# Placement, in the TensorE stream, of the moves of chosen experts into quarter layout during the first chunk's routing

A Trainium2 kernel in raw Bass, reviewed for correctness before it was run.

## The reference

~~~python
import jax, jax.numpy as jnp
from jax import lax
import numpy as np
D_MODEL = 1024
BATCH = 1
SEQ = 1024
DEPTH = 1
D_MIX = D_MODEL
RET_HEADS = 4
RET_QK_DIM = 64
RET_V_DIM = 128
RET_QK = RET_HEADS * RET_QK_DIM
RET_WIDTH = RET_HEADS * RET_V_DIM
GDN_HEADS = 4
GDN_HEAD_DIM = 128
GDN_WIDTH = GDN_HEADS * GDN_HEAD_DIM
CONV_K = 4
CONV_CH = 3 * GDN_WIDTH
CHUNK = 128
ROPE_BASE = 10000.0
NORM_EPS = 1e-6
PEER_HEADS = 8
PEER_KEYS = 128
PEER_EXPERTS = PEER_KEYS * PEER_KEYS
PEER_QDIM = 256
PEER_HALF = PEER_QDIM // 2
PEER_TOPK = 16
PEER_BLOCK = 128
SPLITS = (RET_QK, RET_QK, RET_WIDTH, RET_WIDTH, GDN_WIDTH, GDN_WIDTH, GDN_WIDTH, GDN_WIDTH, GDN_HEADS, GDN_HEADS)
IN_COLS = sum(SPLITS)
kernel_name = 'hybrid_retention_gdn_peer'
def _rmsnorm(x, w):
    xf = x.astype(jnp.float32)
    y = xf * lax.rsqrt(jnp.mean(xf * xf, axis=-1, keepdims=True) + NORM_EPS)
    return (y * w.astype(jnp.float32)).astype(x.dtype)
def _heads(t, n_heads):
    b, t_len, _ = t.shape
    return t.reshape(b, t_len, n_heads, -1).transpose(0, 2, 1, 3)
def _rope(t):
    t_len, d = t.shape[-2], t.shape[-1]
    half = d // 2
    inv = ROPE_BASE ** (-jnp.arange(half, dtype=jnp.float32) / half)
    ang = jnp.arange(t_len, dtype=jnp.float32)[:, None] * inv[None, :]
    cos, sin = jnp.cos(ang), jnp.sin(ang)
    t1, t2 = t[..., :half], t[..., half:]
    return jnp.concatenate([t1 * cos - t2 * sin, t1 * sin + t2 * cos], axis=-1)
def _retention(q, k, v):
    b, h, t_len, dk = q.shape
    n = t_len // CHUNK
    lg = jnp.log1p(-jnp.exp2(-5.0 - jnp.arange(h, dtype=jnp.float32)))
    k = k * (dk ** -0.5)
    q = q.reshape(b, h, n, CHUNK, dk)
    k = k.reshape(b, h, n, CHUNK, dk)
    v = v.reshape(b, h, n, CHUNK, -1)
    idx = jnp.arange(CHUNK, dtype=jnp.float32)
    diff = idx[:, None] - idx[None, :]
    decay = jnp.where(diff >= 0, jnp.exp(lg[:, None, None] * jnp.maximum(diff, 0.0)), 0.0)
    scores = jnp.einsum('bhnid,bhnjd->bhnij', q, k) * decay[None, :, None]
    intra = jnp.einsum('bhnij,bhnje->bhnie', scores, v)
    k_dec = k * jnp.exp(lg[:, None] * (CHUNK - 1.0 - idx))[None, :, None, :, None]
    chunk_kv = jnp.einsum('bhncd,bhnce->nbhde', k_dec, v)
    chunk_decay = jnp.exp(lg * CHUNK)[None, :, None, None]
    def step(state, kv):
        return state * chunk_decay + kv, state
    _, s_prev = lax.scan(step, jnp.zeros_like(chunk_kv[0]), chunk_kv)
    q_dec = q * jnp.exp(lg[:, None] * (idx + 1.0))[None, :, None, :, None]
    inter = jnp.einsum('bhncd,nbhde->bhnce', q_dec, s_prev)
    return (intra + inter).reshape(b, h, t_len, -1)
def _gated_delta_rule(q, k, v, g, beta):
    b, h, t_len, dk = q.shape
    dv = v.shape[-1]
    n = t_len // CHUNK
    q = (q * (dk ** -0.5)).reshape(b, h, n, CHUNK, dk)
    k = k.reshape(b, h, n, CHUNK, dk)
    v = v.reshape(b, h, n, CHUNK, dv)
    g = g.reshape(b, h, n, CHUNK)
    beta = beta.reshape(b, h, n, CHUNK)
    gc = jnp.cumsum(g, axis=-1)
    causal = jnp.tril(jnp.ones((CHUNK, CHUNK), dtype=bool))
    strict = jnp.tril(jnp.ones((CHUNK, CHUNK), dtype=bool), -1)
    gdiff = gc[..., :, None] - gc[..., None, :]
    lmask = jnp.where(causal, jnp.exp(jnp.where(causal, gdiff, 0.0)), 0.0)
    kb = k * beta[..., None]
    kkt = jnp.einsum('bhnid,bhnjd->bhnij', kb, k) * lmask
    m = jnp.eye(CHUNK, dtype=kkt.dtype) + jnp.where(strict, kkt, 0.0)
    rhs = jnp.concatenate([v * beta[..., None], kb * jnp.exp(gc)[..., None]], axis=-1)
    sol = lax.linalg.triangular_solve(m, rhs, left_side=True, lower=True, unit_diagonal=True)
    u, w = sol[..., :dv], sol[..., dv:]
    attn = jnp.einsum('bhnid,bhnjd->bhnij', q, k) * lmask
    q_dec = q * jnp.exp(gc)[..., None]
    glast = gc[..., -1:]
    k_st = k * jnp.exp(glast - gc)[..., None]
    dec = jnp.exp(glast[..., 0])
    xs = tuple(jnp.moveaxis(t, 2, 0) for t in (q_dec, attn, u, w, k_st, dec))
    def step(state, inp):
        qd, at, uc, wc, ks, dc = inp
        v_new = uc - jnp.einsum('bhcd,bhde->bhce', wc, state)
        o = jnp.einsum('bhcd,bhde->bhce', qd, state) + jnp.einsum('bhij,bhje->bhie', at, v_new)
        state = state * dc[..., None, None] + jnp.einsum('bhcd,bhce->bhde', ks, v_new)
        return state, o
    s0 = jnp.zeros((b, h, dk, dv), dtype=q.dtype)
    _, o = lax.scan(step, s0, xs)
    return jnp.moveaxis(o, 0, 2).reshape(b, h, t_len, dv)
def _causal_short_conv(x, w):
    ch = x.shape[-1]
    return lax.conv_general_dilated(x, w[:, None, :], window_strides=(1,), padding=[(CONV_K - 1, 0)],
                                    dimension_numbers=('NWC', 'WIO', 'NWC'), feature_group_count=ch)
def _peer(h, wq, sub_keys, u_tab, v_tab):
    b, t_len, d = h.shape
    hb = h.reshape(-1, PEER_BLOCK, d)
    def block(xb):
        q = (xb @ wq).reshape(PEER_BLOCK, PEER_HEADS, 2, PEER_HALF)
        s = jnp.einsum('thpd,hpkd->thpk', q, sub_keys).astype(jnp.float32)
        s1, i1 = lax.top_k(s[:, :, 0], PEER_TOPK)
        s2, i2 = lax.top_k(s[:, :, 1], PEER_TOPK)
        cand = (s1[..., :, None] + s2[..., None, :]).reshape(PEER_BLOCK, PEER_HEADS, -1)
        cid = (i1[..., :, None] * PEER_KEYS + i2[..., None, :]).reshape(PEER_BLOCK, PEER_HEADS, -1)
        best, pos = lax.top_k(cand, PEER_TOPK)
        ids = jnp.take_along_axis(cid, pos, axis=-1).reshape(PEER_BLOCK, -1)
        gate = jax.nn.softmax(best, axis=-1).reshape(PEER_BLOCK, -1)
        act = jax.nn.gelu(jnp.einsum('tkd,td->tk', u_tab[ids], xb).astype(jnp.float32), approximate=False)
        return jnp.einsum('tk,tkd->td', (gate * act).astype(xb.dtype), v_tab[ids])
    return lax.map(block, hb).reshape(b, t_len, d)
def setup_inputs(seed: int = 0) -> dict:
    key = jax.random.key(seed)
    ks = jax.random.split(key, 16)
    f32 = jnp.float32
    def nrm(k, shape, scale):
        return jax.random.normal(k, shape, f32) * scale
    x = nrm(ks[0], (BATCH, SEQ, D_MODEL), 1.0)
    ln1_w = 1.0 + nrm(ks[1], (DEPTH, D_MODEL), 0.02)
    w_in = nrm(ks[2], (DEPTH, D_MODEL, IN_COLS), D_MODEL ** -0.5)
    ret_norm_w = 1.0 + nrm(ks[3], (DEPTH, RET_WIDTH), 0.02)
    conv_w = nrm(ks[4], (DEPTH, CONV_K, CONV_CH), CONV_K ** -0.5)
    A_log = jnp.log(jax.random.uniform(ks[5], (DEPTH, GDN_HEADS), f32, 1.0, 16.0))
    dt = jnp.exp(jax.random.uniform(ks[6], (DEPTH, GDN_HEADS), f32, np.log(1e-3), np.log(1e-1)))
    dt_bias = dt + jnp.log(-jnp.expm1(-dt))
    gdn_norm_w = 1.0 + nrm(ks[7], (DEPTH, GDN_HEAD_DIM), 0.02)
    w_out = nrm(ks[8], (DEPTH, D_MIX, D_MODEL), D_MIX ** -0.5)
    ln2_w = 1.0 + nrm(ks[9], (DEPTH, D_MODEL), 0.02)
    peer_wq = nrm(ks[10], (DEPTH, D_MODEL, PEER_HEADS * PEER_QDIM), D_MODEL ** -0.5)
    peer_keys = nrm(ks[11], (DEPTH, PEER_HEADS, 2, PEER_KEYS, PEER_HALF), PEER_HALF ** -0.5)
    peer_u = nrm(ks[12], (DEPTH, PEER_EXPERTS, D_MODEL), D_MODEL ** -0.5)
    peer_v = nrm(ks[13], (DEPTH, PEER_EXPERTS, D_MODEL), PEER_HEADS ** -0.5)
    lnf_w = 1.0 + nrm(ks[14], (D_MODEL,), 0.02)
    return {'x': x, 'ln1_w': ln1_w, 'w_in': w_in, 'ret_norm_w': ret_norm_w, 'conv_w': conv_w,
            'A_log': A_log, 'dt_bias': dt_bias, 'gdn_norm_w': gdn_norm_w, 'w_out': w_out,
            'ln2_w': ln2_w, 'peer_wq': peer_wq, 'peer_keys': peer_keys, 'peer_u': peer_u,
            'peer_v': peer_v, 'lnf_w': lnf_w}
def reference(x, ln1_w, w_in, ret_norm_w, conv_w, A_log, dt_bias, gdn_norm_w, w_out,
              ln2_w, peer_wq, peer_keys, peer_u, peer_v, lnf_w):
    f32 = jnp.float32
    offsets = [int(o) for o in np.cumsum(SPLITS)[:-1]]
    for l in range(DEPTH):
        h = _rmsnorm(x, ln1_w[l])
        proj = (h @ w_in[l]).astype(f32)
        rq, rk, rv, rg, gq, gk, gv, gz, ga, gb = jnp.split(proj, offsets, axis=-1)
        q_r = _rope(_heads(rq, RET_HEADS))
        k_r = _rope(_heads(rk, RET_HEADS))
        o_r = _retention(q_r, k_r, _heads(rv, RET_HEADS))
        mu = jnp.mean(o_r, axis=-1, keepdims=True)
        var = jnp.mean(jnp.square(o_r - mu), axis=-1, keepdims=True)
        o_r = ((o_r - mu) * lax.rsqrt(var + NORM_EPS)).transpose(0, 2, 1, 3).reshape(x.shape[0], x.shape[1], RET_WIDTH)
        y_r = o_r * ret_norm_w[l].astype(f32) * jax.nn.silu(rg)
        qkv = jax.nn.silu(_causal_short_conv(jnp.concatenate([gq, gk, gv], axis=-1), conv_w[l].astype(f32)))
        cq, ck, cv = jnp.split(qkv, 3, axis=-1)
        q_g = _heads(cq, GDN_HEADS)
        k_g = _heads(ck, GDN_HEADS)
        q_g = q_g * lax.rsqrt(jnp.sum(q_g * q_g, axis=-1, keepdims=True) + NORM_EPS)
        k_g = k_g * lax.rsqrt(jnp.sum(k_g * k_g, axis=-1, keepdims=True) + NORM_EPS)
        g_dec = -jnp.exp(A_log[l].astype(f32)) * jax.nn.softplus(ga + dt_bias[l].astype(f32))
        beta = jax.nn.sigmoid(gb)
        o_g = _gated_delta_rule(q_g, k_g, _heads(cv, GDN_HEADS),
                                g_dec.transpose(0, 2, 1), beta.transpose(0, 2, 1))
        o_g = _rmsnorm(o_g.transpose(0, 2, 1, 3), gdn_norm_w[l].astype(f32))
        y_g = o_g.reshape(x.shape[0], x.shape[1], GDN_WIDTH) * jax.nn.silu(gz)
        mixed = jnp.concatenate([y_r, y_g], axis=-1).astype(x.dtype)
        x = x + mixed @ w_out[l]
        h2 = _rmsnorm(x, ln2_w[l])
        x = x + _peer(h2, peer_wq[l], peer_keys[l], peer_u[l], peer_v[l])
    return _rmsnorm(x, lnf_w)
_drawn_inputs = setup_inputs
def setup_inputs(seed=0):
    import zlib
    import numpy as np
    out = dict(_drawn_inputs(seed))
    spreads = {}
    factors = {'ret_norm_w': 43.566, 'gdn_norm_w': 40.732, 'lnf_w': 23.71, 'ln2_w': 17.854}
    for name, (base, spread) in spreads.items():
        noise = np.random.default_rng([zlib.crc32(name.encode()), seed]).standard_normal(out[name].shape)
        drawn = base * np.exp(spread * noise) if base else spread * noise
        out[name] = __import__('jax').numpy.asarray(drawn.astype(out[name].dtype))
    for name, factor in factors.items():
        out[name] = (out[name] * factor).astype(out[name].dtype)
    return out
~~~

## The kernel before

This version passed the check below.

Parts that the change does not touch are left out, as marked.

~~~python
from contextlib import ExitStack
import concourse.bass as bass
import numpy as np
from concourse import mybir
ALU = mybir.AluOpType
ACT = mybir.ActivationFunctionType
AX = mybir.AxisListType.X
F32 = mybir.dt.float32
U32 = mybir.dt.uint32
P = 128
D = 1024
KT = D // P
SEQ = 1024
NCH = SEQ // P
H = 4
DV = 128
EPS = 1e-6
WB = 256
IN_BLOCKS, OUT_BLOCKS, Q_BLOCKS = 14, 4, 8
BLOCKS = IN_BLOCKS + OUT_BLOCKS + Q_BLOCKS
PH, TOPK, KEYS = 8, 16, 128
SLOTS = PH * TOPK
QUADS = SLOTS // 4
TURNS = 2 * QUADS
STEPS = NCH * TURNS
LAG = 1
FINISH, ROOT, STORE, SUMS_FREE = 3, 5, 8, 8
SPREAD = {54: (1, 0, 0), 56: (1, 0, 1), 58: (1, 0, 2), 60: (1, 0, 3), 2: (0, 1, 0), 4: (0, 1, 1), 6: (0, 1, 2), 8: (0, 1, 3)}
TAKEN = 2
HELD = {"NT": ("kT", "qk", "beta_row", "vT"), "attn": ("beta_row", "vT"), "ret_norm": ("Q3", "R3", "P4")}
SLOW = {"E": 1, "kst": 2, "vb": 2, "weighed": 2, "NT": 3, "attn": 3}
SEARCH_END = 0.95
EARLY_MIX = ("kk", "ss", "kT", "qk", "beta_row", "vT", "T1")
RING = 10
DIAGS = 6
DOTS = 16
LEVELS = 7
LOWEST = -3.0e38
CANDS = 4 * TOPK + (TOPK - 4) * 4
MASKS = LEVELS - 1
TAB = 1 + 1 + 1 + MASKS + H
BANKS = 6
KIND = ["start", "alone"] + ["first", "second"] * ((NCH - 2) // 2)
JOINT = (2, 3, 4, 5, 6, 7)
TOGETHER = ("x2", "qT", "scores")
def key(n):
    return KIND[n] + "'" * (n in JOINT)
GROUPS = [[(0, 1), (1, 2), (2, 4), (4, PH)] if n == 0 else [(0, 2), (2, 4), (4, PH)]
          for n in range(NCH)]
EARLY = ["w0", "w1"] + [f"uv{i}" for i in (8, 9, 0, 1, 2, 3, 4, 5, 6, 7)]
BUFFER = [EARLY[k % len(EARLY)] for k in range(BLOCKS)]
IN_NAMES = ("gk", "gq", "gv", "rqk", "rv", "rg", "gz")
LATE_NAMES, LATE_EVENTS = IN_NAMES[3:], ("qk_in", "vr_in", "gR_in", "gG_in")
AHEAD = {"start": (0,), "alone": (0,), "first": (0, 1), "second": ()}
# ... lines 55 to 116 left out
KINDS = tuple(dict.fromkeys(key(n) for n in range(NCH)))
USES = {kind: uses_of(kind) for kind in KINDS}
NUSES = {kind: len(USES[kind]) for kind in KINDS}
def started(per, n):
    return sum(per[key(m)] for m in range(n))
ALL_USES = [(n, *u) for n in range(NCH) for u in USES[key(n)]]
PLACE = {(n, u[0]): started(NUSES, n) + i for n in range(NCH) for i, u in enumerate(USES[key(n)])}
def last_fills():
    places = []
    for n, kind in enumerate(KIND):
        if kind == "start":
            places += [None if name in LATE_NAMES else PLACE[n, name] for name in IN_NAMES] + [None, None]
# ... lines 129 to 135 left out
LAST_FILL = last_fills()
# ... lines 137 to 141 left out
LAST_EARLY = {i: max((k for k, b in enumerate(BUFFER) if b == f"uv{i}"), default=None) for i in range(RING)}
FILL = {4: 4, 5: 2, 7: 8, 8: 2, **{mark: 4 for mark in range(9, 21)}, 21: 3, 22: 3, 23: 10}
FIRST_Q = IN_BLOCKS + OUT_BLOCKS
# ... lines 145 to 151 left out
MIXED = ([2, 2.3, 1.7, 1, 1.6, 1.2, 2, 1.5]
         + [1.2, 0.8, 0.7, 0.8, 1.3, 0.8, 1.2, 0.8, 0.7, 0.8, 0.5, 0.8] + [0.6, 0.8, 1.4, 0.6])
PIECES = {key(n): MIXED + [1.15] * 4 + [0.8, 0.8, 0.8] + [1.15] * 4 for n in range(NCH)}
# ... lines 155 to 157 left out
STAGES = [("route", -1, -1), ("mix", 0, -3), ("route", 0, 13), ("mix", 1, 40), ("route", 1, 66), ("mix", 2, 86),
# ... lines 159 to 167 left out
ROUTES = route_spans()
def length(n):
    return ROUTES[n][1] - ROUTES[n][0]
def lead(n):
    if n < 2:
        return 1
    return (20 if n - 1 in JOINT else 30) / length(n - 1)
class Stream:
    def __init__(self, peer_turn, parts=1, known=lambda step: True):
# ... lines 177 to 200 left out
def build(nc, x, w, w_ab, keysT, uv_tab, cols, rows, head_rows, tables, rope, qdec, small, out):
    with ExitStack() as ctx:
        def sb(name, shape, dt=F32):
            return ctx.enter_context(nc.sbuf_tensor(name, [P, *shape], dt))
        def sem(name):
            return ctx.enter_context(nc.semaphore(name))
# ... lines 207 to 268 left out
        row = lambda i, dt=F32: area[:, i, :].bitcast(dt).rearrange("p (z s) -> p z s", z=2)
        top_v, top_if, best = piece(0, 16), piece(1, 16), piece(2, PH)
        sel, pos_f = row(3), row(4)
        top_i, pos2, pos = piece(5, 16, U32), row(6, U32), row(7, U32)[:, 0, :]
# ... lines 273 to 285 left out
        bank = [ctx.enter_context(nc.psum_tensor(f"bank{i}", [P, 512], F32)) for i in range(BANKS + 2)]
# ... lines 287 to 298 left out
        S = {e: sem(e) for e in per_chunk}
# ... lines 300 to 314 left out
        N_FIRST, N_CONST, N_LATE = 2, 5, 4
# ... lines 316 to 331 left out
        def chosen(n, g):
            return sum(len(groups) for groups in GROUPS[0:n]) + g + 1
        def group_of(n, turn):
            return next((g for g, (a, _) in enumerate(GROUPS[n]) if a * TOPK // 4 == turn), None)
        def spread_before(n, half, i=0):
            return spread_made, 8 * n + 4 * half + i
# ... lines 338 to 429 left out
        def _(pe):
# ... lines 431 to 469 left out
            def spread(n, part, i):
                j, z = divmod(i, 2)
                free, freed = queue.pop(next(k for k, (_, e) in enumerate(queue) if e is None or e[0] not in HELD))
                if freed is not None:
                    pe.wait_ge(*event(*freed))
# ... lines 475 to 483 left out
            def take(n, name):
                u = used[0]
                assert ALL_USES[u][:2] == (n, name), (ALL_USES[u], n, name)
                used[0] += 1
                able = [i for i, (_, e) in enumerate(queue) if e is None or e[1] != n or name not in HELD.get(e[0], ())]
                at_ = able[0]
                if name in EARLY_MIX:
# ... lines 491 to 574 left out
            def scores_of(n, name, tiles, b=None):
                b = take(n, name) if b is None else b
                for i, t in enumerate(tiles):
                    last = mm(b[:, P * i:P * i + P], qT[:, t, :], keys_sb[:, t, :], start=True, stop=True)
                given(last)
# ... lines 580 to 605 left out
            def inputs(c, at):
# ... lines 607 to 625 left out
                for a, src in zip(c.ahead, projected):
                    pe.wait_ge(*event("hT", n + a, 1))
                    if n > 0:
                        gate_product(a, src)
                        at(first + 0.7 * (a + 1) / length(n - 1))
                products, done = 14 * len(projected), [0]
                if n > 0:
                    first += 0.7 * len(projected) / length(n - 1)
                def between():
                    done[0] += 1
# ... lines 636 to 657 left out
                pe.wait_ge(*event("sq", n))
                b = take(n, "ss")
                for i in range(H):
                    last = mm(b[:, i:i + 1], norms[:, i, :], ones[:, 0:1], start=True, stop=True)
                given(last)
                turn()
                transposes(n, "kT", lambda i: conv[:, 4 + i, :], 4)
                by_head(n, "qk", conv[:, 4:8, :], conv[:, 0:4, :])
                turn()
                pe.wait_ge(*event("beta_k", n))
                all_rows(n, "beta_row", TT[:, :, :])
                pe.wait_ge(*event("silu_conv", n, 2))
                transposes(n, "vT", lambda i: conv[:, 8 + i, :], 4)
                turn()
                turn()
                turn()
                def ret_transposes():
                    pe.wait_ge(*event("rot", n))
                    transposes(n, "retT",
                               lambda i: ret_rot[:, 2 * i:2 * i + 2, :, :].rearrange("p a z d -> p (a z d)"), 4)
                def ret_scores():
                    pe.wait_ge(*event("ret_qd", n))
                    b = take(n, "ret_s")
                    for h in range(H):
                        last = mm(b[:, P * h:P * h + P], retT[:, 2 + h // 2, :], ret_qz[:, h, :], start=True, stop=True)
                    given(last)
                def ret_out():
                    pe.wait_ge(*event("ret_s", n))
                    pe.wait_ge(*event("vr_in", n))
                    follows(pe, "ret_state", n)
                    b = take(n, "ret_out")
                    for h in range(H):
                        last = mm(b[:, P * h:P * h + P], ret_s[:, h, :], v_r[c.set][:, h, :], start=True, stop=(n == 0))
                        if n > 0:
                            last = mm(b[:, P * h:P * h + P], ret_qd[:, h, :], state_r[:, h // 2, :], start=False, stop=True)
                    given(last)
                    b = take(n, "ret_kv")
                    for h in range(H):
                        p0 = 64 * (h % 2)
                        last = mm(b[p0:p0 + 64, P * (h // 2):P * (h // 2) + P], ret_kd[:, h, :], v_r[c.set][:, h, :],
                                  start=True, stop=True)
                    given(last)
                between = {1: ret_transposes, 2: ret_scores, 3: ret_out}
                if n == 0:
                    between = {level + 1: step for level, step in between.items()}
                pe.wait_ge(*event("T_init", n))
                transposes(n, "T1", lambda h: TT[:, h, :], H)
                turn()
                for i in range(1, LEVELS):
                    pe.wait_ge(*(event("inv_TT", n, 0) if i == 1 else event("inv_T", n, i - 2)))
                    if i == LEVELS - 1:
                        b = take(n, f"P{i}")
                        for h in range(H):
                            last = mm(b[64:128, P * h:P * h + 64], NT[0:64, h, 64:128], T[0:64, h, 0:64], start=True, stop=True)
                        given(last)
                        turn()
                        pe.wait_ge(*event("inv_P", n, i - 1))
                        pe.wait_ge(*event("inv_TT", n, i - 1))
                        b = take(n, f"R{i}")
                        for h in range(H):
                            last = mm(b[0:64, P * h + 64:P * h + 128], Pm[64:128, h, 0:64], TT[64:128, h, 64:128],
                                      start=True, stop=True)
                        given(last)
                        turn()
                        continue
                    by_head(n, f"P{i}", NT, T)
                    if i in between:
                        between[i]()
                    turn()
                    pe.wait_ge(*event("inv_P", n, i - 1))
                    pe.wait_ge(*event("inv_TT", n, i - 1))
                    by_head(n, f"Q{i}", TT, Pm)
                    by_head(n, f"R{i}", Pm, TT)
                    turn()
                def mixed_transposes(j):
                    transposes(n, f"mT{j}", lambda i: rowbuf[:, P * (4 * j + i):P * (4 * j + i) + P], 4)
                if n == 0:
                    pe.wait_ge(*event("ret_mixed", n))
                    mixed_transposes(0)
                pe.wait_ge(*event("inv_TT", n, LEVELS - 1))
                if n > 0:
                    pe.wait_ge(*event("kbe", n))
                    by_head(n, "wT", kbe, TT)
                turn()
                if n > 0:
                    pe.wait_ge(*event("wT", n))
                    follows(pe, "gdn_state", n)
                b = take(n, "vnew")
                for h in range(H):
                    last = mm(b[:, P * h:P * h + P], TT[:, h, :], vb[:, h, :], start=True, stop=(n == 0))
                    if n > 0:
                        last = mm(b[:, P * h:P * h + P], wT[:, h, :], state_g[:, h, :], start=False, stop=True)
                given(last)
                turn()
                pe.wait_ge(*event("vnew", n))
                if n > 0:
                    pe.wait_ge(*event("qd", n))
                b = take(n, "gdn_out")
                for h in range(H):
                    if n > 0:
                        mm(b[:, P * h:P * h + P], qdT[:, h, :], state_g[:, h, :], start=True, stop=False)
                    last = mm(b[:, P * h:P * h + P], attnT[:, h, :], vnew[:, h, :], start=(n == 0), stop=True)
                given(last)
                by_head(n, "gdn_kv", kst, vnew)
                turn()
                pe.wait_ge(*event("mixed", n))
                if n == 0:
                    mixed_transposes(1)
                    for _ in range(OUT_BLOCKS * KT // 2):
                        next(late)
                    for _ in range(5):
                        turn()
                else:
                    pe.wait_ge(*event("ret_mixed", n))
                    for j in range(2):
                        mixed_transposes(j)
                    turn()
                    if key(n) == "first'":
                        return
                    pe.wait_ge(*event("mT", n, 1))
                    if c.joint:
                        out_and_first_queries(n, turn)
                        return
                    for j in range(2):
                        project(n, f"out{j}", rows_product, [actT], turn)
                    turn()
                turn()
                for j in range(2):
                    pe.wait_ge(*event("x2", n, j))
                    transposes(n, f"h2T{j}", lambda i: acc[n % 2][:, P * (4 * j + i):P * (4 * j + i) + P], 4)
                turn()
                pe.wait_ge(*event("h2T", n, 1))
                if n == 0:
                    pe.wait_ge(late_in, 16 * N_LATE)
                if n == 0:
                    given(cols_product(take(n, "q0a"), 0, weight_block(), actT))
                    pe.wait_ge(*event("first_q", n))
                    scores_of(n, "s0a", (0, 1))
                    for _ in range(4):
                        turn()
                    return
                project(n, "q0", cols_product, [actT], turn)
                next_queries(n, 1, turn)
            def out_and_first_queries(n, turn):
                for j in range(2):
                    project(n, f"out{j}", rows_product, [actT, actT_ahead], turn, ("-", ""))
                turn()
                turn()
                for m, mark in ((n - 1, "-"), (n, "")):
                    for j in range(2):
                        pe.wait_ge(*event("x2", m, j))
                        transposes(n, f"h2T{j}" + mark, lambda i: acc[m % 2][:, P * (4 * j + i):P * (4 * j + i) + P], 4)
                    turn()
                pe.wait_ge(*event("h2T", n, 1))
                project(n, "q0", cols_product, [actT, actT_ahead], turn, ("-", ""))
                normed_rows(n, "-")
                next_joint_queries(n, 1, turn)
            def normed_rows(n, mark="", src=actT):
                for part in range(2):
                    b, t0 = take(n, f"rows{part}" + mark), 64 * part
                    for k in range(4):
                        for z in range(2):
                            last = mm(b[64 * z:64 * z + 64, P * k:P * k + P], src[:, 4 * z + k, t0:t0 + 64],
                                      ident, start=True, stop=True)
                    given(last)
            def to_quarters(n, g):
                a, z = GROUPS[n][g]
                mine, quads = slice(TOPK * a, TOPK * z), TOPK // 4 * (z - a)
                free, freed = queue.pop(next(k for k, (_, e) in enumerate(queue) if e is None or e[0] not in HELD))
                if freed is not None:
                    pe.wait_ge(*event(*freed))
                queue.append((free, ("weighed", n, g)))
                bank_of[n, f"chosen{g}"] = free
                pe.wait_ge(chosen_rows, chosen(n, g))
                for j in range(4):
                    into = free[:, 2 * quads * j:2 * quads * j + 2 * quads].rearrange("p (w k) -> p w k", w=2)
                    for q in range(4):
                        made = mm(into[32 * q:32 * q + 32, :, :], ident[:, 32 * j:32 * j + 32],
                                  sel[:, :, mine].rearrange("p w (k q) -> p q w k", q=4)[:, q, :, :], start=True, stop=True)
                made.then_inc(moved, 1)
            def nothing():
                pass
            def rest_of_queries(at):
                given(cols_product(take(0, "q0b"), 0, weight_block(), actT))
                pe.wait_ge(*event("qT", 0, 0))
                scores_of(0, "s0b", (2, 3))
                normed_rows(0)
                for i in range(4):
                    spread(0, 0, i)
                at(0.12)
                for j, f in ((1, 0.2), (2, 0.3), (3, 0.35)):
                    project(0, f"q{j}", cols_product, [actT], nothing)
                    sub_scores(0, (j,))
                    at(f)
            def route(n, move):
                waiting = [(SEARCH_END * z / PH + (-0.01 if n == 0 else 0.4 / length(n)), g) for g, (_, z) in enumerate(GROUPS[n])
                           ] if n >= 0 else []
                def at(f):
                    while waiting and waiting[0][0] <= f:
                        place, g = waiting.pop(0)
                        move(place)
                        to_quarters(n, g)
                    move(f)
                if n == 0:
                    rest_of_queries(at)
                elif key(n) == "first'":
                    steps = iter(range(1, 9))
                    for j in (2, 3):
                        next_joint_queries(n + 1, j, lambda: at(next(steps) / length(n)))
                    at(9 / length(n))
                    banks = [take(n + 1, "s3" + mark) for mark in ("-", "")]
                    for a in range(2):
                        joint_scores(n + a, 3, banks[a])
                elif n in JOINT:
                    normed_rows(n, "", actT_ahead)
                elif n > 0:
                    steps = iter(range(1, 5))
                    for j in (2, 3):
                        next_queries(n, j, lambda: at(next(steps) / length(n)))
                    at(5 / length(n))
                    sub_scores(n, (3,))
                    normed_rows(n)
                if n == 0:
                    inputs(Chunk(1), lambda f: at(0.15 + 0.85 * f))
                elif n + 1 < NCH and KIND[n + 1] != "second":
                    inputs(Chunk(n + 1), at)
                at(1)
            chunks(upto, route, mix)
            assert used[0] == len(ALL_USES) and blk[0] == 2 * len(LAST_FILL)
        @block.scalar
        def _(act):
            A = nc.scalar.activation
            def peer_turn(step):
                if step < STEPS:
                    n, turn = divmod(step, TURNS)
                    half, quad = divmod(turn, QUADS)
                    if group_of(n, turn) is not None:
                        act.wait_ge(weighed, chosen(n, group_of(n, turn)))
                    for j in range(2):
                        made = A(gated[:, step % 2, j, :], stack, ACT.Copy,
                                 scale=gate[n % 2][:, 2 * half + j, quad:quad + 1])
                    made.then_inc(S["gated"], 1)
                    act.wait_ge(u_used, 2 * step + 2)
                    d0 = 2 * step % DOTS
                    A(gelu[:, step % 2, :], dots[:, d0:d0 + 2], ACT.Gelu).then_inc(S["gelu"], 1)
                    if 2 * step >= DIAGS:
                        act.wait_ge(v_used, step - DIAGS // 2 + 1)
                    act.wait_ge(S["gated"], step + 1)
                    act.wait_ge(S["gelu"], step + 1)
                    for j in range(2):
                        made = A(diag[:, (2 * step + j) % DIAGS, :], gated[:, step % 2, j, :], ACT.Copy,
                                 scale=gelu[:, step % 2, j:j + 1])
                    made.then_inc(diag_made, 1)
                n, turn = divmod(step, TURNS)
                if (turn - TAKEN) in SPREAD and step < STEPS:
                    later, part, i = SPREAD[turn - TAKEN]
                    if n + later < NCH:
                        spread_out(n + later, part, i)
                if step > QUADS and turn % QUADS in (FINISH, ROOT, STORE):
                    {FINISH: finish, ROOT: root_of_half, STORE: store}[turn % QUADS](*divmod(step // QUADS - 1, 2))
            def spread_out(n, part, i):
                j, z = divmod(i, 2)
                act.wait_ge(*spread_before(n, part, i + 1))
                if n > 0:
                    act.wait_ge(u_used, 2 * (TURNS * n - QUADS * (1 - part)))
                A(h2[part][:, j, 512 * z:512 * z + 512], bank_of[n, f"rep{4 * part + i}"][:, :], ACT.Copy).then_inc(S["rep"], 1)
            def finish(n, part):
                act.wait_ge(v_used, TURNS * n + QUADS * (part + 1))
                if n > 0 or part > 0:
                    act.wait_ge(y_stored[1 - part], 64 * (n + part))
                A(y_half[:, :], sums[n][part][:, :], ACT.Square, scale=D ** -0.5, accum_out=st[:, 58:59]).then_inc(S["yss"], 1)
            def root_of_half(n, part):
                act.wait_ge(*event("y_sum", n, part))
                A(st[:, 60:61], st[:, 59:60], ACT.Sqrt, bias=eps_col[:, 0:1]).then_inc(S["sqrt_y"], 1)
            def store(n, part):
                act.wait_ge(*event("y_out", n, part))
                for j in range(2):
                    for z in range(2):
                        o, t0 = 64 * j + 32 * z, 64 * part + 32 * j
                        act.dma_start(out[n][t0:t0 + 32, 512 * z:512 * z + 512], y_half[o:o + 32, :]).then_inc(y_stored[part], 16)
            upto = Stream(peer_turn)
            def heads(ap):
                return ap[:, :].rearrange("p (h t) -> p h t", t=P)
            def put(name, use, dst, c, f=ACT.Copy, **kw):
                A(dst, heads(filled(act, use, c)), f, **kw).then_inc(S[name], 1)
            def columns(name, use, dst, scale, c):
                b = filled(act, use, c)
                for i in range(4):
                    last = A(dst(i), b[:, P * i:P * i + P], ACT.Copy, scale=scale(i))
                last.then_inc(S[name], 1)
            def inputs(c, at):
                n, ahead = c.n, c.ahead
                at(0.14 * lead(n))
                if n == 0:
                    act.wait_ge(start_up, 3)
                    A(st[:, 84:85], eps_col[:, 0:1], ACT.Sqrt)
                mine = slice(0, D // 2 if n == 0 else D)
                junk = actT[:, :, :].rearrange("p k t -> p (k t)")
                for a in ahead:
                    if a:
                        act.wait_ge(ahead_loaded, 16 * c.pair + 16)
                        act.wait_ge(*event("ss1", n))
                    else:
                        act.wait_ge(x_loaded, 16 * c.rows_loads)
                    A(junk, x_ahead if a else rowbuf[:, :], ACT.Square, accum_out=st[:, 61 * a:61 * a + 1]
                      ).then_inc(S["ss1"], 1)
                for a in ahead:
                    act.wait_ge(*event("ss1", n + a))
                    A(st[:, 61 * a + 1:61 * a + 2], st[:, 61 * a:61 * a + 1], ACT.Sqrt, bias=eps_col[:, 0:1], scale=1.0 / D
                      ).then_inc(S["sqrt1"], 1)
                at(0.20 if n < 2 else 0.24 * lead(n))
                for a in ahead:
                    rows_in = x_ahead if a else rowbuf[:, :]
                    act.wait_ge(*event("rstd1", n + a))
                    A(rows_in[:, mine], rows_in[:, mine], ACT.Copy, scale=st[:, 61 * a + 2:61 * a + 3]
                      ).then_inc(S["x_norm"], 1)
                if n == 0:
                    act.wait_ge(first_in, 16 * N_FIRST)
                first = 0.25 if n < 2 else 0.29 * lead(n)
                at(first - 0.02)
                for a in ahead:
                    for j in range(2 if n > 0 else 1):
                        columns("hT", f"xT{j}" + "+" * a, lambda i: (actT_ahead if a else actT)[:, 4 * j + i, :],
                                lambda i: lnT[:, 0, 4 * j + i:4 * j + i + 1], c)
                if n == 0:
                    act.wait_ge(const_in, 16 * N_CONST)
                    A(exp_a[:, :], a_log, ACT.Exp).then_inc(start_up, 1)
                def gates_in():
                    for a in ahead:
                        A(ab[a][:, :, :].rearrange("p a h -> p (a h)"), filled(act, "ab" + "+" * a, c)[:, 0:2 * H], ACT.Copy
                          ).then_inc(S["ab_in"], 1)
                at(first + 0.02)
                if n > 0:
                    gates_in()
                done = [0]
                def take_in(name, use, sets, f=ACT.Copy):
                    done[0] += 1
                    for a in ahead:
                        ready = done[0] - (0.25 if len(ahead) > 1 and a == 0 else 0)
                        at(first + (1 - first) * min(1, (ready + 0.15) / 7))
                        put(name, use + "+" * a, sets[a], c, f)
                follows(act, "conv_done", n)
                for j, use in ((1, "gk"), (0, "gq"), (2, "gv")):
                    take_in(f"conv_in{j}", use, [x_[:, 4 * j:4 * j + 4, 3:P + 3] for x_ in conv_in])
                    if n == 0 and use == "gk":
                        gates_in()
                        softplus(c)
                if c.kind == "start":
                    for dst, src in ((ret_qdec[:, :, :], qdec), (smalls[:, :], small),
                                     (keys_sb[:, :, :], keysT), (lnf_rows[:, :], rows)):
                        act.dma_start(dst, src).then_inc(late_in, 16)
                    return
                follows(act, "ret_qd", n)
                take_in("qk_in", "rqk", [x_[:, :, :, :].rearrange("p (a h) z d -> p a (h z d)", a=4) for x_ in qk_r])
                follows(act, "ret_state", n)
                take_in("vr_in", "rv", [x_[:, :, :] for x_ in v_r])
                follows(act, "ret_mixed", n)
                take_in("gR_in", "rg", [x_[:, :, :] for x_ in gate_r], ACT.Silu)
                follows(act, "mixed", n)
                take_in("gG_in", "gz", [x_[:, :, :] for x_ in gate_g], ACT.Silu)
            def late_in_(i):
                into = (qk_r[0][:, :, :, :].rearrange("p (a h) z d -> p a (h z d)", a=4), v_r[0][:, :, :],
                        gate_r[0][:, :, :], gate_g[0][:, :, :])[i]
                act.wait_ge(late_made, i + 1)
                A(into, heads(y_ps[i % 2]), ACT.Copy if i < 2 else ACT.Silu).then_inc(S[LATE_EVENTS[i]], 1)
            def softplus(c):
                act.wait_ge(*event("ab_in", c.n))
                act.wait_ge(*event("sp_in", c.n))
                A(st[:, 8:12], st[:, 4:8], ACT.Exp)
                A(st[:, 12:16], ab[c.set][:, 1, :], ACT.Exp, scale=-1.0).then_inc(S["exp_ab"], 1)
                act.wait_ge(*event("exp_ab", c.n))
                A(st[:, 16:20], st[:, 8:12], ACT.Ln, bias=1.0).then_inc(S["ln_ab"], 1)
            def mix(c, turn):
                n = c.n
                def conv_silu(j, place):
                    act.wait_ge(*event("conv_done", n, place))
                    A(conv[:, 4 * j:4 * j + 4, :], conv[:, 4 * j:4 * j + 4, :], ACT.Silu).then_inc(S["silu_conv"], 1)
                def roots():
                    b = filled(act, "ss", c)
                    A(st[:, root][:, 0:H], b[:, 0:H], ACT.Sqrt, bias=eps_col[:, 1:2], scale=float(DV))
                    act.wait_ge(*event("kk_sums", n))
                    A(st[:, root][:, H:2 * H], st[:, 88:92], ACT.Sqrt, bias=eps_col[:, 0:1]).then_inc(S["norm_in"], 1)
                def decays():
                    act.wait_ge(*event("diff", n))
                    A(cmask[:, :, :], cmask[:, :, :], ACT.Exp)
                    A(st[:, 36:44], st[:, 44:52], ACT.Exp).then_inc(S["exp_diff"], 1)
                    put("E", "gc_row", expg[:, :, :], c, ACT.Exp)
                if n > 0:
                    softplus(c)
                turn()
                conv_silu(1, 0)
# ... lines 1049 to 1185 left out
            def gates(n, g):
                act.wait_ge(gate_in, chosen(n, g))
                some = slice(*GROUPS[n][g])
                A(best[:, some, :], best[:, some, :], ACT.Exp).then_inc(gate_exp, 1)
            def route(n, move):
                waiting = [(SEARCH_END * (a + 0.8 * (z - a)) / PH, g) for g, (a, z) in enumerate(GROUPS[n])] if n > 0 else []
                if n == 0:
                    waiting = [(0.22, 1), (0.45, 2), (0.90, 3)]
                def at(f):
                    while waiting and waiting[0][0] <= f:
                        place, g = waiting.pop(0)
                        move(place)
                        gates(n, g)
# ... lines 1199 to 1211 left out
                elif key(n) == "first'":
                    both = Chunk(n + 1)
                    at(2.3 / length(n))
                    put_joint_scores(both, 1)
                    at(4.2 / length(n))
                    put_queries(both, 2)
                    at(6.3 / length(n))
                    put_joint_scores(both, 2)
                    at(8.2 / length(n))
                    put_queries(both, 3)
                    at(9.3 / length(n))
                    put_joint_scores(both, 3)
                elif n in JOINT:
                    normed_rows(c, n)
                elif n > 0:
                    at(1.3 / length(n))
                    put_scores(c, 1)
                    at(2.2 / length(n))
                    put("qT", "q2", qT[:, 8:12, :], c)
                    at(3.3 / length(n))
                    put_scores(c, 2)
                    at(4.2 / length(n))
                    put("qT", "q3", qT[:, 12:16, :], c)
                    at(5.3 / length(n))
                    put_scores(c, 3)
                    normed_rows(c, n)
# ... lines 1238 to 1248 left out
        def _(dve):
            V = nc.vector
# ... lines 1251 to 1541 left out
            def route(n, at):
# ... lines 1543 to 1557 left out
                def piece(cost):
                    cost *= len(some) / 4
                    costs[0] += cost
                    before, here = costs[0] - cost, costs[0]
                    at(SEARCH_END * here / (2 * costs[1]))
                    if before < early * 2 * costs[1] <= here:
                        reciprocals()
                def top16(tiles, src, vals, index, cost):
                    for o in (0, 8):
# ... lines 1567 to 1580 left out
                        piece(cost if o else 0.7 * cost)
                for g, (a, z) in enumerate(GROUPS[n]):
                    costs[0] = a * costs[1] / 4
                    if z == 1:
# ... lines 1585 to 1642 left out
            def settle():
                if not unsettled:
                    return
                n, g = unsettled.pop(0)
                a, z = GROUPS[n][g]
                here, quads = slice(TOPK // 4 * a, TOPK // 4 * z), TOPK // 4 * (z - a)
                dve.wait_ge(moved, chosen(n, g))
# ... lines 1650 to 1654 left out
                dve.wait_ge(weighed, chosen(n, g))
                chosen_turns[0] = TURNS * n + (TOPK // 4 * z if z < PH else TURNS)
            chunks(upto, route, mix)
            finish(NCH - 1, 1)
            scale(NCH - 1, 1)
def shape_tables():
# ... lines 1661 to 1680 left out
    small = np.concatenate([small, np.tile(np.eye(P // 4), (4, 1))], 1)
    return tables, rope, qdec, np.ascontiguousarray(small, np.float32)
def kernel(**inputs):
# ... lines 1684 to 1697 left out
    arrays = {
# ... lines 1699 to 1701 left out
        "rows": np.repeat(np.tile(a["lnf_w"].reshape(2, D // 2), (2, 1)), P // 4, axis=0), "head_rows": head_rows,
# ... lines 1703 to 1706 left out
    args = [nc.dram_tensor(k, v.shape, mybir.dt.from_np(v.dtype), kind="ExternalInput").ap() for k, v in arrays.items()]
    args.append(nc.dram_tensor("y", (NCH, P, D), F32, kind="ExternalOutput").ap())
# ... lines 1709 to 1712 left out
~~~

## The change

The route stage schedules `to_quarters` on the TensorE at fractions of the stage, one call per group of heads, so that gathers and gate weights for the PEER turns can start early. For chunk 0 the offset from the estimated end of each group's search goes from -0.01 to -0.04. The moves of groups 1 to 3 then sit earlier in the TensorE stream, among the query projections and the next chunk's input projections. The aim is that the TensorE is already waiting when a selection is ready, rather than being inside another projection.

~~~diff
--- before.py
+++ after.py
@@ -849,9 +849,9 @@
                     project(0, f"q{j}", cols_product, [actT], nothing)
                     sub_scores(0, (j,))
                     at(f)
             def route(n, move):
-                waiting = [(SEARCH_END * z / PH + (-0.01 if n == 0 else 0.4 / length(n)), g) for g, (_, z) in enumerate(GROUPS[n])
+                waiting = [(SEARCH_END * z / PH + (-0.04 if n == 0 else 0.4 / length(n)), g) for g, (_, z) in enumerate(GROUPS[n])
                            ] if n >= 0 else []
                 def at(f):
                     while waiting and waiting[0][0] <= f:
                         place, g = waiting.pop(0)
~~~

## The check

The check is the build for the chip, then a run in the instruction-level simulator with its race detector on. The run must end, and the outputs must be finite and agree with the reference within bounds. The ways it can end:

A. it passes
B. a data race: two accesses to the same memory (SBUF, PSUM or DRAM) that nothing orders, a PSUM bank conflict among them
C. a semaphore race: a wait that different increments can meet, or an increment or clear that is not ordered with a wait and can change what the wait sees
D. deadlock or hang: instructions wait on each other for ever, whether the build finds the cycle, the simulator stops, or the run times out
E. NaN or inf turns up in an output or on the way
F. wrong values: finite, but they differ from the reference by more than the check allows
G. a read of memory that was never written or still holds another tile's data, or an access out of bounds
H. the build refuses the kernel: no space, an operand or instruction that the hardware rules do not allow, or a check of the builder such as low-precision accumulation
I. the chip stops the program with an error

## The review, before the run

The edit changes only where `to_quarters(0, g)` falls in the PE's program order. Shapes and arithmetic are unchanged. The risks are therefore order: blocking waits, bank rotation, and the peer turns emitted around each move.

**Places, with numbers.** `GROUPS[0]` ends at z = 1, 2, 4, 8, so `SEARCH_END * z / PH` is 0.119, 0.2375, 0.475, 0.95.
- Old places: 0.109, 0.2275, 0.465, 0.94.
- New places: 0.079, 0.1975, 0.435, 0.91.

**Group 0.** The first call is `at(0.12)`. Both values fall under it, so the order is unchanged.

**Group 1.** `rest_of_queries` runs `for j, f in ((1, 0.2), (2, 0.3), (3, 0.35))`, with projection and scores before each `at(f)`.
- The old 0.2275 missed `at(0.2)`, so the move came after q2 and s2.
- The new 0.1975 is caught by `at(0.2)`, so the PE now executes `pe.wait_ge(chosen_rows, chosen(n, g))` (value 2) before it issues q2.

What must happen for `chosen_rows` to reach 2:
- Head 1's scores come from s0b, which is already issued, so the search itself does not need q2.
- The moved tile has two planes (`w=2`). The bank's free event is `("weighed", n, g)`, and ACT waits on `weighed` before it reads `gate`. The second plane is therefore very probably the gate weight.
- The gate needs ACT's `gates(n, g)`, which does `A(best..., ACT.Exp).then_inc(gate_exp, 1)`.

ACT places these calls for chunk 0 by `waiting = [(0.22, 1), (0.45, 2), (0.90, 3)]`. Before the edit each PE place lay after ACT's: 0.2275 > 0.22, 0.465 > 0.45, 0.94 > 0.90. After it, groups 1 and 2 are reversed: 0.1975 < 0.22 and 0.435 < 0.45.

ACT's chunk-0 routing body is not shown. If it mirrors the PE's loop, its `at(0.2)` does not reach 0.22. It then evacuates q2 and s2 and reaches `gates(0, 1)` only at 0.3. The cycle would be:
- PE waits for `chosen_rows`;
- DVE waits for `gate_exp`;
- ACT waits for q2's bank to be filled;
- q2 sits behind the PE's wait.

Each engine follows its own instruction stream, as the Trainium skill's "Trainium Architecture — The Big Picture" describes, so nothing lets q2 overtake. Only an ACT `at` of at least 0.22 before the q2 evacuation would save it. This is the place that deserves the least trust.

**Group 2.** The PE move now comes at about the first half-product of gk. ACT's first call past 0.45 is in `take_in` for gk: 0.15 + 0.85·0.373 = 0.467, before `put`. For its inputs ACT therefore needs from the TensorE only xT and ab first, and the PE's `gate_product` (ab) precedes its product loop. No cycle is seen.

**Group 3.** PE at 0.91 comes after ACT's 0.90. ACT's gate falls before the rg evacuation, and the products it needs are already issued. Safe.

**Banks.** `to_quarters` pops the oldest free entry, waits for its event and records `bank_of`. Group 1's move now takes a bank last used by a chunk-0 spread, released by `rep`. q2 and s2 shift by one in the rotation. Every reuse still has its event wait, so no PSUM race follows. Moves are not in `ALL_USES`, so the assertions hold.

**Counts.** `moved` gets one increment per group, in the same group order. `chosen(n, g)` is unchanged.

**Weight and gather buffers.** q2's blocks 22 and 23 lie in uv6 and uv7, first gathered into for turn 3. Group 1's selection is due around turn 0 or 1, so that reuse adds no cycle of its own.

**Peer turns.** Before group 2's move the PE emits roughly through turn 3. ACT's turn 4 needs `v_used` of 2 and the spread made at turn 2, both earlier.

**Numerics and uninitialised reads.** Nothing is computed differently, and `sel` is still read only after `chosen_rows`.

Chances: A 0.27, B 0.02, C 0.01, D 0.67, E 0.005, F 0.01, G 0.005, H 0.01, I 0.00.
Forecast: D

## The result

The version deadlocked.

~~~text
DeadlockException: Deadlock detected!
simulate(): machine quiescent with 44 timeline(s) still parked — deadlock:
  core 0 I-107: parked on SemWait { wait: SyncWait { sync_type: semaphore, id: 192, ant_name: Some("w_free"), wait_mode: sem_ge_imm, wait_value: Some(12), wait_reg: None }, receive_overhead_ns: 0 }
  core 0 I-13235: parked on SemWait { wait: SyncWait { sync_type: semaphore, id: 179, ant_name: Some("bank_full"), wait_mode: sem_ge_imm, wait_value: Some(52), wait_reg: None }, receive_overhead_ns: 8 }
  core 0 I-13237: parked on DeviceAcquire { device: Engine { engine: Activation, component: WAIT_STAGE }, role: OTHER, parts: DeviceParts { mask: 65535, mode: 0 } }
  core 0 I-19517: parked on SemWait { wait: SyncWait { sync_type: semaphore, id: 176, ant_name: Some("gate_exp"), wait_mode: sem_ge_imm, wait_value: Some(2), wait_reg: None }, receive_overhead_ns: 7 }
  core 0 I-19519: parked on DeviceAcquire { device: Engine { engine: DVE, component: WAIT_STAGE }, role: OTHER, parts: DeviceParts { mask: 65535, mode: 0 } }
  core 0 I-19521: parked on DeviceAcquire { device: Engine { engine: DVE, component: WAIT_STAGE }, role: OTHER, parts: DeviceParts { mask: 65535, mode: 0 } }
  core 0 I-19523: parked on DeviceAcquire { device: Engine { engine: DVE, component: WAIT_STAGE }, role: OTHER, parts: DeviceParts { mask: 65535, mode: 0 } }
  core 0 I-384: parked on SemWait { wait: SyncWait { sync_type: semaphore, id: 192, ant_name: Some("w_free"), wait_mode: sem_ge_imm, wait_value: Some(11), wait_reg: None }, receive_overhead_ns: 8 }
  core 0 I-5076: parked on DeviceAcquire { device: Engine { engine: PE, component: WAIT_STAGE }, role: OTHER, parts: DeviceParts { mask: 65535, mode: 0 } }
  core 0 I-5076: parked on SemWait { wait: SyncWait { sync_type: semaphore, id: 173, ant_name: Some("chosen_rows"), wait_mode: sem_ge_imm, wait_value: Some(2), wait_reg: None }, receive_overhead_ns: 29 }
  core 0 I-5077: parked on DeviceAcquire { device: Engine { engine: PE, component: WAIT_STAGE }, role: OTHER, parts: DeviceParts { mask: 65535, mode: 0 } }
  core 0 I-5078: parked on DeviceAcquire { device: Engine { engine: PE, component: WAIT_STAGE }, role: OTHER, parts: DeviceParts { mask: 65535, mode: 0 } }
  core 0 I-5079: parked on DeviceAcquire { device: Engine { engine: PE, component: WAIT_STAGE }, role: OTHER, parts: DeviceParts { mask: 65535, mode: 0 } }
  core 0 I-5080: parked on DeviceAcquire { device: Engine { engine: PE, component: WAIT_STAGE }, role: OTHER, parts: DeviceParts { mask: 65535, mode: 0 } }
[cut]
~~~

## The repair

A later version passed the same check. Against the failing version:

~~~diff
--- before.py
+++ after.py
@@ -1184,19 +1184,19 @@
                         act.wait_ge(*spread_before(n - 1, part, 4))
                     A(hrows[:, part, :], b[:, :], ACT.Copy, scale=second_norm(n)[2][:, 1 + part:2 + part]).then_inc(S["hrows"], 1)
             def gates(n, g):
                 act.wait_ge(gate_in, chosen(n, g))
                 some = slice(*GROUPS[n][g])
                 A(best[:, some, :], best[:, some, :], ACT.Exp).then_inc(gate_exp, 1)
             def route(n, move):
                 waiting = [(SEARCH_END * (a + 0.8 * (z - a)) / PH, g) for g, (a, z) in enumerate(GROUPS[n])] if n > 0 else []
                 if n == 0:
-                    waiting = [(0.22, 1), (0.45, 2), (0.90, 3)]
+                    waiting = [(0.19, 1), (0.45, 2), (0.90, 3)]
                 def at(f):
                     while waiting and waiting[0][0] <= f:
                         place, g = waiting.pop(0)
                         move(place)
                         gates(n, g)
                     move(f)
                 c = Chunk(n) if n >= 0 else None
                 if n == 0:
                     two(c, "qT", "q0b", qT[:, 2:4, :])
~~~

## Why

The fault is a circular wait between three engines during chunk 0's routing. The edited offset starts it by moving one `to_quarters` call in the TensorE stream.

**The arithmetic.** `GROUPS[0]` is `(0, 1), (1, 2), (2, 4), (4, PH)`, so group 1 ends at z = 2 and `SEARCH_END * z / PH` is 0.2375. With -0.01 its place was 0.2275; with -0.04 it is 0.1975. In `rest_of_queries` the loop `for j, f in ((1, 0.2), (2, 0.3), (3, 0.35))` issues q*j* and its scores, then calls `at(f)`.
- Before the change, `at(0.2)` left group 1 waiting. It was taken at `at(0.3)`, after q2 and its scores.
- After the change, 0.1975 <= 0.2, so `at(0.2)` takes it at the end of the trip with j = 1, before `project(0, "q2", ...)`.

**Code order on each engine.**
- TensorE: `pe.wait_ge(chosen_rows, chosen(n, g))` for group 1 now stands before q2. `chosen(0, 1)` is 0 + 1 + 1 = 2, and the tool shows PE parked on `chosen_rows` with `wait_value: Some(2)`.
- VectorE: it is parked on `gate_exp` with value 2. Later DVE instructions are queued behind it. The increment that takes `chosen_rows` to 2 very probably lies behind that wait.
- ScalarE: the exponential is `A(best[:, some, :], best[:, some, :], ACT.Exp).then_inc(gate_exp, 1)` in `gates`. For group 1 it was placed by `(0.22, 1)`. ACT is parked on `bank_full` with value 52, ahead of that exponential.

So PE waits for DVE's selection and DVE waits for ACT's exponential. ACT waits for a bank that only a later TensorE product fills, and that product stands behind PE's wait. None of the three can move. The two `w_free` waits fit reuses of buffers that hold weight blocks, held up because the TensorE has stopped consuming blocks; they look like consequences.

**The repair.** One line changes: `(0.22, 1)` becomes `(0.19, 1)` in ACT's chunk-0 list. Group 1's exponential moves earlier in the ScalarE stream, ahead of the bank wait that held it. `gate_exp` can then reach 2 before q2 exists, so DVE can finish the selection and PE's early wait is met. This cures the fault: a producer now precedes the wait that had blocked it, and no check is loosened. The -0.04 offset on the TensorE stays.

The repair leaves `(0.45, 2)` alone, although the TensorE's place for group 2 is now 0.435. That version passed, so a smaller fraction on the consumer is not a fault by itself. What matters is whether the producer, before its call, needs something that the waiting engine issues after its wait.

**Not settled.** ACT's chunk-0 route body beyond the one statement in the repair's context, the list of bank uses and DVE's increment of `chosen_rows` are not printed. That `bank_full` 52 is q2's bank is therefore the natural reading, not a counted one. Which engines hold the `w_free` waits is not shown, and the tool's list is cut.

## On a chip

Yes, it would very probably hang on a chip too, ending in an execution timeout (not run): the cycle is made of real semaphore waits in each engine's own instruction stream. The Trainium skill's "Debugging Trainium Hangs" lists an unsatisfiable set of semaphore waits as a cause of kernel hangs, and nothing shown lets a later matmul pass the blocked wait.

## The review in hindsight

The review was right. The deciding step was to turn the offset into program order: 0.2275 missed `at(0.2)` and 0.1975 does not, so PE's wait for value 2 moves ahead of q2. It then compared that place with ACT's `waiting = [(0.22, 1), (0.45, 2), (0.90, 3)]` and followed the second plane of `sel` back to `gate_exp`. Three of the five semaphore waits in the tool's text are the three of its cycle: `chosen_rows`, `gate_exp` and a bank not yet filled. The other two, on `w_free`, it did not name.

It also separated group 1 from group 2, whose fractions are reversed as well. It found no cycle for group 2, because the TensorE products that ACT's call there needs are already issued. The repair supports this: it leaves 0.45 unchanged and passes.

ACT's route body for chunk 0 is left out, so its assumption that ACT mirrors the PE's steps had to stay an inference, and the review said so.

One remark decided nothing. "Group 1's selection is due around turn 0 or 1" fits the `STAGES` entries `("mix", 0, -3)` and `("route", 0, 13)` if they bound the stage by turns -3 and 13, but the code that reads them is left out. `group_of` ties the first use of group 1 to turn 4, since `a * TOPK // 4` is 4 for a = 1; that is a later point and does not contradict it.

## What to carry to other kernels

When a placement constant moves a blocking wait earlier in one engine's stream, turn the number into program order and list what that engine no longer issues before the wait. Then follow the awaited semaphore back through every engine and check that no producer on the way needs one of those delayed instructions. Placement constants on the consumer and producer engines belong together, but compare what each engine must wait for before its call: here one reversed pair deadlocked, and another was still reversed in the version that passed.
